# A change to a kernel

A Trainium2 kernel in raw Bass. Each change is traced through the code before it is run; then its result is given, and at the end why.

## The inputs

From the reference program:

~~~python
D_MODEL = 1024
BATCH = 1
SEQ = 1024
DEPTH = 1
DEC_BATCH = 1
DEC_SEQ = 32
PAST_LEN = 256
CHUNK = 64
N_META = 16
HEAD_DIM = 64
A_HEADS = 8
A_KV_HEADS = 2
A_GROUP = A_HEADS // A_KV_HEADS
A_WINDOW = 128
A_WIN_CHUNKS = A_WINDOW // CHUNK
B_HEADS = 8
SB_BLOCK = 128
ROPE_THETA = 10000.0
N_GROUPS = 4
EXPERTS_PER_GROUP = 8
N_EXPERTS = N_GROUPS * EXPERTS_PER_GROUP
TOP_K = 2
D_EXPERT = 512
MOE_BLOCK = 128
LN_EPS = 1e-5
NEG_INF = -1e30
ALPHA = (2 * DEPTH) ** 0.25
BETA_INIT = (8 * DEPTH) ** -0.25
A_Q = A_HEADS * HEAD_DIM
A_KV = A_KV_HEADS * HEAD_DIM
B_W = B_HEADS * HEAD_DIM
OFF_QA = 0
OFF_KA = OFF_QA + A_Q
OFF_VA = OFF_KA + A_KV
OFF_QB = OFF_VA + A_KV
OFF_KB = OFF_QB + B_W
OFF_VB = OFF_KB + B_W
OFF_GA = OFF_VB + B_W
OFF_GB = OFF_GA + D_MODEL
IN_W = OFF_GB + D_MODEL
kernel_name = 'hybrid_swa_sink_stickbreak_hmoe_stream'
~~~

The reference program's inputs, by name, type and shape:

~~~text
x_prompt: float32 [1, 1024, 1024]
x_sample: float32 [1, 32, 1024]
cache_a_k: float32 [1, 1, 128, 2, 64]
cache_a_v: float32 [1, 1, 128, 2, 64]
cache_b_k: float32 [1, 1, 256, 8, 64]
cache_b_v: float32 [1, 1, 256, 8, 64]
meta_tokens: float32 [16, 1024]
w_in: float32 [1, 1024, 4352]
attn_sinks: float32 [1, 8]
w_oa: float32 [1, 512, 1024]
w_ob: float32 [1, 512, 1024]
w_out: float32 [1, 1024, 1024]
ln1_g: float32 [1, 1024]
ln1_b: float32 [1, 1024]
w_router_group: float32 [1, 1024, 4]
b_router_group: float32 [1, 4]
w_router_expert: float32 [1, 1024, 32]
b_router_expert: float32 [1, 32]
w_gate: float32 [1, 32, 1024, 512]
w_up: float32 [1, 32, 1024, 512]
w_down: float32 [1, 32, 512, 1024]
ln2_g: float32 [1, 1024]
ln2_b: float32 [1, 1024]
~~~

## The kernel

This version passes the check below. Parts that the changes do not touch are left out, as marked.

~~~python
from contextlib import ExitStack
import concourse.bass as bass
from concourse import mybir
ALU = mybir.AluOpType
ACT = mybir.ActivationFunctionType
AX = mybir.AxisListType
F32 = mybir.dt.float32
F32R = mybir.dt.float32r
I32 = mybir.dt.int32
U32 = mybir.dt.uint32
P = 128
D = 1024
SEQ, DEC, META, PAST = 1024, 32, 16, 256
TOK = SEQ + DEC + META
LIVE = SEQ + DEC
SAM, MET = SEQ, SEQ + DEC
KD = D // P
# ... lines 18 to 22 left out
NE, NG, EPG = 32, 4, 8
DE = 512
MAXBLK = NE + 2 * LIVE // P
# ... lines 26 to 31 left out
NCH = 18
# ... lines 33 to 53 left out
NUNIT = len(UNITS)
UPP = NUNIT // PAIRS
BW = META + 3 * P
# ... lines 57 to 61 left out
def closes(n):
    return n == NUNIT or UNITS[n][2] == 0
# ... lines 64 to 73 left out
NGATE = 2 * KD
NTHIRD = 3 * NGATE
# ... lines 76 to 79 left out
GATE_OF = {n: gates_by(n) - 1 for n in range(NUNIT) if gates_by(n) > gates_by(n - 1)}
# ... lines 81 to 83 left out
NTL = NT + 1
NR = NG + NE
# ... lines 86 to 92 stand in the diff
YB = 5
HH = DE // 2
# ... lines 95 to 97 left out
K_IOTA = K_SMASK + NH * DEC
K_TOK = K_IOTA + MAXBLK + 1
K_HALF = K_TOK + NTL
K_N = K_HALF + 1
def rows_of(t):
    return P if t < NT else DEC
def build(nc, io):
    with ExitStack() as ctx:
# ... lines 106 to 108 left out
        h_rows = nc.dram_tensor("h_rows", [LIVE, D], F32, kind="Internal").ap()
        gates = nc.dram_tensor("gates", [KD, P, 2, LIVE], F32, kind="Internal").ap()
        y_rows = nc.dram_tensor("y_rows", [MAXBLK * P, D], F32, kind="Internal").ap()
        class Region:
            def __init__(self, base):
                self.at = base
            def take(self, name, shape, dt=F32):
                n = 4
                for k in shape[1:]:
                    n *= k
                t = nc.alloc_sbuf_tensor_at(name, shape, dt, offset=self.at)
                self.at += (n + 31) // 32 * 32
                assert self.at <= limit, (name, self.at, limit)
                return t
            def split(self, name, shape):
                hi = self.take(name + "_hi", shape, F32R)
                raw = nc.alloc_sbuf_tensor_at(name + "_raw", shape, F32, offset=self.at)
                return raw, hi, self.take(name + "_lo", shape, F32R)
        ps = ctx.enter_context(nc.psum_tensor("ps", [P, 8, 512], F32))
        keep = Region((nc.sbuf_base + 31) // 32 * 32)
        const = keep.take("const", [P, K_N])
        ident, ntri, nones, sup, ones, blkmask, rot = (const[:, k:k + P] for k in range(0, 7 * P, P))
# ... lines 131 to 133 left out
        iota = const[:, K_IOTA:K_IOTA + MAXBLK + 1]
        sinks = keep.take("sinks", [P, NH])
        sinks_s = keep.take("sinks_s", [P, 2])
        base = keep.at
# ... lines 138 to 183 left out
        nc_u = work - NCH * TOK * 4
# ... lines 185 to 198 left out
        r = Region(base)
        oraw, ohi, olo = r.split("wout", [P, KD, D])
# ... lines 201 to 206 stand in the diff
        ms_hi = [r.take(f"ms_hi{n}", [P, KD, P], F32R) for n in range(2)]
        ms_lo = [r.take(f"ms_lo{n}", [P, KD, P], F32R) for n in range(2)]
        xn = [r.take(f"xn{n}", [P, D]) for n in range(2)]
        hT = r.take("hT", [P, KD, P])
# ... lines 211 to 219 stand in the diff
        g2 = r.take("g2", [P, D])
        b2 = r.take("b2", [P, D])
        wr = r.take("wr", [P, KD, NR])
# ... lines 223 to 241 stand in the diff
        tile_i = r.take("tile_i", [P, NTL, 2], I32)
# ... lines 243 to 254 stand in the diff
        ydest = r.take("ydest", [P, NTL, 2], I32)
        scratch_end = r.at
# ... lines 257 to 271 left out
        yb = r.take("yb", [P, D])
        assert r.at <= work - 2 * 4096 - 64
# ... lines 274 to 280 stand in the diff
        sems = {}
        def s(name):
            if name not in sems:
                sems[name] = sem(name)
            return sems[name]
# ... lines 286 to 293 left out
        def _(sp):
            for k in range(KD):
                sp.dma_start(xraw[:, k, :], io["xT"][:, k, :]).then_inc(s(f"k_in{k}"), 16)
                if k < 2:
                    sp.dma_start(wraw[k][:], io["w_u"][CHUNKS[k]]).then_inc(s(f"w_in{k}"), 16)
            sp.dma_start(const[:], io["const"]).then_inc(s("const_in"), 16)
            sp.dma_start(cos[:], io["cos"]).then_inc(s("const_in"), 16)
            sp.dma_start(sin[:], io["sin"]).then_inc(s("const_in"), 16)
# ... lines 302 to 338 left out
            for f in range(NTHIRD - LATE):
                put_gate(f)
                c, j = f // 3, f % 3
                if j == 2 and c + 2 < NGATE:
                    sp.dma_start(graw[c % 2][:], io["w_mix"][(c + 2) // 2, c % 2]).then_inc(s(f"gate_in{c % 2}"), 16)
                if 0 <= f // 3 < (MAXBLK - NE) // 2 and f % 3 == 1:
                    g = NE + 2 * (f // 3)
                    sp.dma_start(y_rows[P * g:P * g + 2 * P, :].rearrange("(b p) d -> p b d", p=P),
                                 as_f32(xh[:, 0:1, 0:D]).to_broadcast([P, 2, D])).then_inc(s("stored"), 16)
# ... lines 348 to 355 left out
            for k in range(KD):
                sp.dma_start(oraw[:, k, :], io["w_out"][k]).then_inc(s(f"k_in{k}"), 16)
# ... lines 358 to 361 left out
                    take_gates(k + 2)
            sp.wait_ge(s("x_mm"), 3 * KD)
# ... lines 364 to 393 stand in the diff
                for n in range(3):
                    for q in range(2):
                        sp.wait_ge(s(f"w_used{n}"), 2 * b - 1 + q)
                        load_piece(e, n, q)
            for t in range(NTL):
                M = rows_of(t)
                sp.wait_ge(s("out_done"), t + 1)
                sp.dma_start(io["y"][P * t:P * t + M, :], on[t % 2][0:M, :]).then_inc(s(f"y_out{t % 2}"), 16)
# ... lines 402 to 407 left out
        def _(pe):
# ... lines 409 to 643 left out
            def s_values():
# ... lines 645 to 647 left out
                for a in range(2):
                    rows = slice(HD * a, HD * a + HD)
                    for m in range(PAIRS):
                        h = 2 * m + a
                        o = ps[rows, OUT_B, DEC * m:DEC * m + DEC]
                        for k, v in enumerate((cv_b[:, 0, HD * h:HD * h + HD], cv_b[:, 1, HD * h:HD * h + HD],
                                               vall_m[:, m, rows], vall_s[:, m, rows])):
                            at = P * (4 * a + k) + DEC * m
# ... lines 656 to 709 left out
            for i in range(KD):
                for j in range(3):
# ... lines 712 to 732 stand in the diff
                    last = pe.matmul(ps[0:M, 6, 0:NR], hT[:, k, 0:M], wr[:, k, :], start=k == 0, stop=k == KD - 1)
                last.then_inc(s("r_mm"), 1)
# ... lines 735 to 740 stand in the diff
                    later.insert(0, (seen[b], t0))
                last = pe.matmul(o, sup, chosen[:, t0:t1, :].rearrange("p t e -> p (t e)"), start=True,
                                 stop=not later, skip_group_check=True)
                for n, (x, t) in enumerate(later):
                    last = pe.matmul(o[:, NE * (t - t0):].rearrange("p (t e) -> p t e", e=NE), ones,
                                     x.rearrange("p (o e) -> p o e", o=1).to_broadcast([P, t1 - t, NE]), start=False,
                                     stop=n == len(later) - 1, skip_group_check=True)
                last.then_inc(s("r_pos"), 1)
            def fill_tokens(n0, n1):
                for n in range(n0, n1):
                    M = rows_of(n // 2)
                    pe.wait_ge(s("r_onehot"), n + 1)
                    pe.matmul(ps[:, 7, 0:NCOL], at_slot[n % RING][0:M, :], at_col[n % RING][0:M, :], start=n == 0,
                              stop=n == 2 * NTL - 1, skip_group_check=True).then_inc(s("r_filled"), 1)
            pe.wait_ge(s("m_read"), 3 * KD + 2)
            for t in range(NTL):
                M, n = rows_of(t), t % 2
                pe.wait_ge(s("ms_split"), t + 1)
                if t >= 2:
                    pe.wait_ge(s("r_added"), t - 1)
# ... lines 761 to 787 stand in the diff
                    last = pe.transpose(ps[:, 2 + k // 4, P * (k % 4):P * (k % 4) + P], xg[:, P * k:P * k + P], ident)
# ... lines 789 to 836 left out
        def _(act):
# ... lines 838 to 988 left out
            def hT_drain(t):
                M = rows_of(t)
                act.wait_ge(s("hT_tr"), t + 1)
                if t:
                    act.wait_ge(s("r_mm"), t)
                for c in range(2):
                    act.activation(hT[:, 4 * c:4 * c + 4, 0:M],
                                   ps[:, 4 + c, :].rearrange("p (k m) -> p k m", k=4)[:, :, 0:M], ACT.Copy
                                   ).then_inc(s("hT_out"), 1)
            def normalise(n, M, x):
                act.wait_ge(s("rstd"), 2 * n + 2)
                act.activation(x, x, ACT.Identity, bias=mv[n % 2][0:M, 5:6], scale=mv[n % 2][0:M, 4:5]
                               ).then_inc(s("normed"), 1)
            def route_exp(b):
                t0, t1 = BATCH[b]
                act.wait_ge(s("r_less"), b + 1)
                act.activation(gexp[:, t0:t1, :], gd[:, t0:t1, :], ACT.Exp).then_inc(s("r_exp"), 1)
                act.wait_ge(s("r_gap"), b + 1)
                act.activation(second[:, t0:t1, :], gap[:, t0:t1, :], ACT.Exp).then_inc(s("r_exp"), 1)
            act.wait_ge(s("m_out"), 3 * KD + 1)
            ms_round(0)
            for t in range(NTL):
                if t + 1 < NTL:
# ... lines 1012 to 1021 stand in the diff
                for c in range(2):
                    act.activation(yb[:, 512 * c:512 * c + 512], ps[:, 5 + c, :], ACT.Copy).then_inc(s("y_read"), 1)
                act.wait_ge(s("y_read"), 2 * done)
                act.dma_start(y_rows[bass.ds(P * (done - 1), P), :], yb[:]).then_inc(s("rows_out"), 16)
            def round_third(n, e, pieces=range(4)):
                for q in pieces:
                    if q % 2 == 0:
                        act.wait_ge(s(E_IN[n][q // 2]), E_IN_BEFORE[n][q // 2] + 16 * e + 16)
                    c = slice(PIECE * q, PIECE * q + PIECE)
                    act.activation(e_hi[n][:, c], e_raw[n][:, c], ACT.Copy).then_inc(s("d_hi" if n == 2 else "e_hi"), 1)
# ... lines 1032 to 1059 left out
            def more_blocks(e, b):
                last = act.value_load(last_blk[0:1, bass.ds(e, 1)], min_val=0, max_val=MAXBLK - 1)
                with act.If(last > b):
                    with act.Fori(b + 1, last + 1) as more:
                        drain_y(more)
                        silu(0, more)
                        round_h(0, more)
# ... lines 1067 to 1075 stand in the diff
            act.wait_ge(s("plan"), 3)
            more_blocks(0, 0)
# ... lines 1078 to 1094 left out
        def _(dve):
            steps = [0]
            def link(ins):
                steps[0] += 1
                ins.then_inc(s("dve_step"), 1)
                dve.wait_ge(s("dve_step"), steps[0])
# ... lines 1101 to 1207 left out
            def sticks(n):
# ... lines 1209 to 1212 left out
                if not opens(n):
                    dve.wait_ge(s("b_scan"), 2 * n)
                    first = BW - width(n - 1)
# ... lines 1216 to 1228 left out
                dve.tensor_tensor(wgt[n % 2][:, :, 0:W], x[:, :, BW + 1 - W:BW + 1], x[:, :, BW - W:BW],
                                  ALU.subtract).then_inc(s("b_w"), 1)
            def drain_of(n):
                p, i, lo, hi = UNITS[n]
                tile = NT * p + i
                dve.wait_ge(s("b_pv"), n + 1)
                dve.tensor_copy(U[:, C_QB + p, P * i:P * i + P], ps[:, OUT_B, 0:P]).then_inc(s("b_out"), 1)
# ... lines 1236 to 1244 left out
            for n in range(NUNIT + 1):
                sticks(n)
# ... lines 1247 to 1257 stand in the diff
                dve.wait_ge(s("mix_hi"), i + 1)
                dve.tensor_tensor(mlo[i % 2][:], mraw[i % 2][:], as_f32(mhi[i % 2][:]), ALU.subtract
# ... lines 1260 to 1266 left out
            def mix_of(i, j):
# ... lines 1268 to 1270 left out
                if q == 0:
                    dve.wait_ge(s("gate_mm"), NTHIRD)
# ... lines 1273 to 1280 left out
                dve.tensor_tensor(mT[:, i, cols], mixa[:], mixb[:], ALU.add).then_inc(s("m_out"), 1)
            for i in range(KD):
                for j in range(3):
# ... lines 1284 to 1286 left out
                    if j == 1:
                        dve.wait_ge(s("o_hi"), i + 1)
                        dve.tensor_tensor(olo[:, i, :], oraw[:, i, :], as_f32(ohi[:, i, :]), ALU.subtract
# ... lines 1290 to 1295 stand in the diff
                dve.tensor_tensor(ms_lo[n][:, :, 0:M], mT[:, :, P * t:P * t + M], as_f32(ms_hi[n][:, :, 0:M]),
                                  ALU.subtract).then_inc(s("ms_split"), 1)
            def stats(n, M, x):
# ... lines 1299 to 1304 left out
                dve.tensor_scalar(v[:, 2:3], v[:, 1:2], EPS, None, ALU.add).then_inc(s("var_out"), 1)
                dve.tensor_scalar(v[:, 3:4], v[:, 0:1], -1.0, None, ALU.mult).then_inc(s("var_out"), 1)
            def norm1(t):
                M, n = rows_of(t), t % 2
                h = hkeep[0:M, t, :]
                dve.wait_ge(s("o_mm"), t + 1)
                dve.wait_ge(s(f"xn_in{n}"), 16 * (t // 2) + 16)
                dve.scalar_tensor_tensor(out=halves(h), in0=halves(xn[n][0:M, :]), scalar=ALPHA,
                                         in1=ps[0:M, 2 * n:2 * n + 2, :], op0=ALU.mult, op1=ALU.add
# ... lines 1314 to 1325 stand in the diff
                link(dve.tensor_reduce(out, m, AX.X, ALU.max))
                return order
            def route(b):
                t0, t1 = BATCH[b]
                T, t = t1 - t0, slice(t0, t1)
                dve.wait_ge(s("r_read"), t1)
# ... lines 1332 to 1353 left out
                dve.tensor_reduce(gap[:, t, :], ed2[:, 0:T, :], AX.X, ALU.max).then_inc(s("r_gap"), 1)
                dve.wait_ge(s("r_gap"), b + 1)
                link(dve.tensor_tensor(ed2[:, 0:T, :], ed2[:, 0:T, :], gap[:, t, :].to_broadcast([P, T, EPG]),
                                       ALU.subtract))
                order = first_top(erank[:, t, 1:2], em[:, 0:T, :], ed2[:, 0:T, :], EPG, T)
# ... lines 1359 to 1367 stand in the diff
                if b:
                    link(dve.tensor_reduce(seen[b + 1][:], chosen[:, t, :].rearrange("p t e -> p e t"), AX.X, ALU.add))
                    dve.tensor_tensor(seen[b + 1][:], seen[b + 1][:], seen[b][:], ALU.add).then_inc(s("r_chosen"), 1)
# ... lines 1371 to 1377 left out
            def place(b):
                t0, t1 = BATCH[b]
                T, t = t1 - t0, slice(t0, t1)
                at = ps[:, 6, PLACES:PLACES + NE * T].rearrange("p (t o e) -> p t o e", t=T, o=1)
                dve.wait_ge(s("r_pos"), b + 1)
                dve.tensor_tensor(posx[:, 0:T], onehot[:, t], at.to_broadcast([P, T, 2, NE]), ALU.mult
                                  ).then_inc(s("r_loc"), 1)
                dve.wait_ge(s("r_loc"), b + 1)
                link(dve.tensor_reduce(loc[:, t, :], posx[:, 0:T], AX.X, ALU.add))
# ... lines 1387 to 1394 stand in the diff
                for n in range(n0, n1):
# ... lines 1396 to 1406 stand in the diff
                dve.wait_ge(s("r_exp"), 2 * b + 2)
                link(dve.tensor_reduce(gsum[:, t, :], gexp[:, t, :], AX.X, ALU.add))
                link(dve.scalar_tensor_tensor(out=eden[:, t, :], in0=second[:, t, :], scalar=1.0, in1=gsum[:, t, :],
# ... lines 1410 to 1467 stand in the diff
                        dve.wait_ge(s("d_hi"), 4 * e + (q + 1))
                    else:
                        dve.wait_ge(s("e_hi"), 8 * e + (4 * n + q + 1))
# ... lines 1471 to 1476 stand in the diff
                    dve.wait_ge(s("hb_tr"), 2 * (b - 1) + (half + 1))
# ... lines 1478 to 1480 left out
            def rest_x(b):
                for c in range(2):
                    dve.wait_ge(s("xb_hi"), 2 * b + (c + 1))
                    dve.tensor_tensor(xb_lo[:, 4 * c:4 * c + 4, :], ps[:, 2 + c, :].rearrange("p (k m) -> p k m", k=4),
                                      as_f32(xb_hi[:, 4 * c:4 * c + 4, :]), ALU.subtract
                                      ).then_inc(s("xb_split"), 1)
# ... lines 1487 to 1503 left out
            def more_blocks(e, b):
                last = dve.value_load(last_blk[0:1, bass.ds(e, 1)], min_val=0, max_val=MAXBLK - 1)
                with dve.If(last > b):
                    with dve.Fori(b + 1, last + 1) as more:
                        hidden(0, more, False)
                        rest_h(0, more)
# ... lines 1510 to 1524 stand in the diff
                b = dve.value_load(last_blk[0:1, bass.ds(e - 1, 1)], min_val=0, max_val=MAXBLK - 2) + 1
                new_expert(b, e)
# ... lines 1527 to 1533 stand in the diff
            link(dve.tensor_reduce(yfirst[:], own, AX.X, ALU.add))
            dve.tensor_tensor(ydest[:].rearrange("p t k -> p (t k)"), yfirst[:], loc[:].rearrange("p t k -> p (t k)"),
                              ALU.add).then_inc(s("ydest"), 1)
# ... lines 1537 to 1542 stand in the diff
            for t in range(NTL):
                M, n = rows_of(t), t % YB
# ... lines 1545 to 1555 left out
        def _(pool):
            pool.wait_ge(s("rope_done"), 3 * NROPE)
            pool.tensor_copy(qas_s[:], U[:, C_QA:C_QA + 4, SAM:MET]).then_inc(s("as_staged"), 1)
            for i in range(NT):
                pool.wait_ge(s("a_qhi"), i + 1)
                pool.tensor_tensor(qal[i % 2][:], U[:, C_QA:C_QA + 4, P * i:P * i + P], as_f32(qah[i % 2][:]),
                                   ALU.subtract).then_inc(s("a_qlo"), 1)
# ... lines 1563 to 1569 left out
            def rstd(n, M):
                v = mv[n % 2][0:M]
                pool.wait_ge(s("var_out"), 2 * n + 2)
                pool.tensor_tensor(v[:, 4:5], v[:, 2:3], const[0:M, K_HALF:K_HALF + 1], ALU.pow
                                   ).then_inc(s("rstd"), 1)
                pool.wait_ge(s("rstd"), 2 * n + 1)
# ... lines 1576 to 1581 stand in the diff
                h = hkeep[0:M, t, :]
                rstd(t, M)
                gain(t, h, g1[0:M, :])
                pool.wait_ge(s("gained"), t + 1)
                pool.tensor_tensor(h, h, b1[0:M, :], ALU.add).then_inc(s("h_done"), 1)
            pool.wait_ge(s("rows_out"), 16 * NTL)
            def step(count):
                pool.wait_ge(s("pool_step"), count)
                pool.tensor_tensor(tick[:], zero[0:1, :], zero[0:1, :], ALU.add).then_inc(s("pool_step"), 1)
            def fetch(b, first):
                if not first:
                    column = pool.value_load(blk_i[0:1, 1, bass.ds(b, 1)], min_val=0, max_val=NE * NTL - 1)
# ... lines 1594 to 1601 stand in the diff
                                        in_offset=bass.IndirectOffsetOnAxis(ap=idx[:, 0:1], axis=0)
                                        ).then_inc(s("x_got"), 16)
            def more_blocks(e, b):
                last = pool.value_load(last_blk[0:1, bass.ds(e, 1)], min_val=0, max_val=MAXBLK - 1)
# ... lines 1606 to 1613 stand in the diff
            with pool.Fori(1, NE) as e:
                b = pool.value_load(last_blk[0:1, bass.ds(e - 1, 1)], min_val=0, max_val=MAXBLK - 2) + 1
# ... lines 1616 to 1618 left out
            pool.wait_ge(s("rows_out"), 16 * NTL + 16 * nb)
# ... lines 1620 to 1638 left out
def constants(np):
# ... lines 1640 to 1654 left out
    const = np.concatenate([np.asarray(c, np.float32) for c in cols], axis=1)
# ... lines 1656 to 1660 left out
def lay_out(np, x):
    a = {k: np.asarray(v) for k, v in x.items()}
    const, cos, sin = constants(np)
# ... lines 1664 to 1683 left out
    for k in ("ln1_g", "ln1_b", "ln2_g", "ln2_b"):
# ... lines 1685 to 1691 stand in the diff
    moe[:, 0:2] = gu.transpose(1, 4, 3, 2, 0, 5).reshape(NE, 2, P, GC)
# ... lines 1693 to 1696 left out
def kernel(**inputs):
# ... lines 1698 to 1702 left out
    io = {k: nc.dram_tensor(k, v.shape, mybir.dt.from_np(v.dtype), kind="ExternalInput").ap()
          for k, v in arrays.items()}
    for k, shape in _OUTS.items():
        io[k] = nc.dram_tensor(k, shape, F32, kind="ExternalOutput").ap()
# ... lines 1707 to 1714 left out
    return tuple(np.ascontiguousarray(x) for x in out)
~~~

## The check

Each version is built for the chip and then run in the instruction-level simulator with its race detector on. The run must end, and the outputs must be finite and agree with the reference within bounds. A version can fail by a data race, a semaphore race, a deadlock, NaN or inf, wrong values, a read of memory that it has not written, or a refusal by the build. The simulator fills memory that was never written with NaN and refuses most reads of bytes that still belong to an earlier tile.

## Change 1, to the kernel above

~~~diff
--- before.py
+++ after.py
@@ -86,7 +86,8 @@
 GC = KD * DE
 SILU_SET = "silu_and_others"
 NCOL = NE * NTL
-BATCH = [(0, 4), (4, 7), (7, NTL)]
+BATCH = [(0, 4), (4, 6), (6, NTL)]
+TB = 4
 RING = 4
 PLACES = 64
 PIECE = GC // 4
@@ -201,6 +202,11 @@
         mixa = r.take("mixa", [P, TW])
         mixb = r.take("mixb", [P, TW])
         assert r.at <= nc_u
+        r = Region(base + 2 * 4 * KD * D)
+        lg = r.take("lg", [P, NTL, NR])
+        elm = r.take("elm", [P, TB, NG, EPG])
+        seen = [r.take(f"seen{n}", [P, NE]) for n in range(len(BATCH) + 1)]
+        assert r.at <= nc_u
         r = Region(nc_u)
         hkeep = r.take("hkeep", [P, NTL, D])
         moe_small = r.at
@@ -211,9 +217,9 @@
         g1 = r.take("g1", [P, D])
         assert r.at <= work
         tokens = r.take("tokens", [P, NCOL], I32)
+        ring_at = r.at
         at_col = [r.take(f"at_col{n}", [P, NCOL]) for n in range(RING)]
         count = r.take("count", [P, NCOL])
-        seen = [r.take(f"seen{n}", [P, NE]) for n in range(len(BATCH) + 1)]
         assert r.at <= work
         r = Region(after_m)
         b1 = r.take("b1", [P, D])
@@ -223,19 +229,21 @@
         rbias = r.take("rbias", [P, NR])
         bn = r.take("bn", [P, 2, 6])
         mv = [r.take(f"mv{n}", [P, 6]) for n in range(2)]
-        lg = r.take("lg", [P, NTL, NR])
+        gcol = r.take("gcol", [P, KD])
+        bcol = r.take("bcol", [P, KD])
+        wsum = r.take("wsum", [P, NR])
+        wbias = r.take("wbias", [P, NR])
+        shift = r.take("shift", [P, NR])
         falling = r.take("falling", [P, EPG])
-        gtop, elow, etop, e2top, gsum, eden = (r.take(n, [P, NTL, 1]) for n in ("gtop", "elow", "etop", "e2top", "gsum",
-                                                                               "eden"))
+        gtop, elow, etop, gsum, eden, gap, second = (r.take(n, [P, NTL, 1]) for n in
+                                                     ("gtop", "elow", "etop", "gsum", "eden", "gap", "second"))
         gd, gm, gsel, gexp = (r.take(n, [P, NTL, NG]) for n in ("gd", "gm", "gsel", "gexp"))
-        elm = r.take("elm", [P, 4, NG, EPG])
-        ed, em, ed2 = (r.take(n, [P, 4, EPG]) for n in ("ed", "em", "ed2"))
-        eoh = r.take("eoh", [P, 4, 2, EPG])
+        ed, em, ed2 = (r.take(n, [P, TB, EPG]) for n in ("ed", "em", "ed2"))
+        eoh = r.take("eoh", [P, TB, 2, EPG])
         erank = r.take("erank", [P, NTL, 2])
-        gap, second = (r.take(n, [P, NTL, 1]) for n in ("gap", "second"))
         onehot = r.take("onehot", [P, NTL, 2, NE])
         chosen = r.take("chosen", [P, NTL, NE])
-        posx = r.take("posx", [P, 4, 2, NE])
+        posx = r.take("posx", [P, TB, 2, NE])
         exk = r.take("exk", [P, NTL, 2])
         loc = r.take("loc", [P, NTL, 2])
         prow = r.take("prow", [P, NTL, 2])
@@ -243,12 +251,14 @@
         tile_f = r.take("tile_f", [P, NTL, 2])
         slot = r.take("slot", [P, NTL, 2])
         colx = r.take("colx", [P, NTL, 2])
+        slot_at = r.at
         at_slot = [r.take(f"at_slot{n}", [P, P]) for n in range(RING)]
         cnt_i = r.take("cnt_i", [P, NE], I32)
         nblk = r.take("nblk", [P, NE])
-        cum = [r.take("cum", [P, NE])]
+        total = r.take("total", [P, NE])
         first_row = r.take("first_row", [P, NE])
-        blk = r.take("blk", [1, 4, MAXBLK + 1])
+        reach = r.take("reach", [P, NE])
+        blk = r.take("blk", [P, 4])
         blk_i = r.take("blk_i", [1, 2, MAXBLK + 1], I32)
         last_blk = r.take("last_blk", [1, NE], I32)
         yfirst = r.take("yfirst", [P, 2 * NTL])
@@ -274,7 +284,7 @@
         idx = nc.alloc_sbuf_tensor_at("idx", [P, 1], I32, offset=scratch_end)
         tick = nc.alloc_sbuf_tensor_at("tick", [1, 1], F32, offset=scratch_end + 32)
         assert scratch_end + 64 <= limit
-        cmp = nc.alloc_sbuf_tensor_at("cmp", [P, NTL * 2 * NE * 3], F32, offset=r.at)
+        cmp = nc.alloc_sbuf_tensor_at("cmp", [P, NTL * 2 * NE], F32, offset=r.at)
         r = Region(base)
         yg = [[r.take(f"yg{n}{k}", [P, D]) for k in range(2)] for n in range(YB)]
         on = [r.take(f"on{n}", [P, D]) for n in range(2)]
@@ -364,30 +374,37 @@
             sp.wait_ge(s("m_out"), 3 * KD + 1)
             for n in range(2):
                 sp.dma_start(xn[n][:], io["x_nat"][P * n:P * n + P, :]).then_inc(s(f"xn_in{n}"), 16)
-            for dst, src in ((rbias, "b_r"), (g1, "ln1_g"), (b1, "ln1_b"), (g2, "ln2_g"), (b2, "ln2_b")):
-                sp.dma_start(dst[:], io[src].partition_broadcast(P)).then_inc(s("ln_in"), 16)
-            sp.dma_start(wr[:], io["w_r"]).then_inc(s("ln_in"), 16)
-            sp.dma_start(count[:], io["count"].partition_broadcast(P)).then_inc(s("ln_in"), 16)
-            for t in range(NTL):
-                M = rows_of(t)
-                sp.wait_ge(s("h_done"), t + 1)
-                sp.dma_start(h_rows[P * t:P * t + M, :], hkeep[0:M, t, :]).then_inc(s("rows_out"), 16)
-                if t + 2 < NTL:
-                    M2 = rows_of(t + 2)
-                    sp.dma_start(xn[t % 2][0:M2, :], io["x_nat"][P * (t + 2):P * (t + 2) + M2, :]
-                                 ).then_inc(s(f"xn_in{t % 2}"), 16)
+            for dst, src in ((g1, "ln1_g"), (b1, "ln1_b")):
+                sp.dma_start(dst[:], io[src].partition_broadcast(P)).then_inc(s("ln1_in"), 16)
+            sp.dma_start(wr[:], io["w_r"]).then_inc(s("wr_in"), 16)
+            sp.dma_start(rbias[:], io["b_r"].partition_broadcast(P)).then_inc(s("wr_in"), 16)
+            for dst, src in ((g2, "ln2_g"), (b2, "ln2_b")):
+                sp.dma_start(dst[:], io[src].partition_broadcast(P)).then_inc(s("ln2_in"), 16)
             def load_piece(e, n, q):
                 c = slice(2 * PIECE * q, 2 * PIECE * q + 2 * PIECE)
                 src = io["w_moe"][bass.ds(e, 1), n, :, c].rearrange("a p c -> (a p) c")
                 sp.dma_start(e_raw[n][:, c], src).then_inc(s(E_IN[n][q]), 16)
+            def put_rows(t):
+                M = rows_of(t)
+                sp.wait_ge(s("h_done"), t + 1)
+                sp.dma_start(h_rows[P * t:P * t + M, :], hkeep[0:M, t, :]).then_inc(s("rows_out"), 16)
+            for t in range(NTL - 2):
+                M = rows_of(t + 2)
+                sp.wait_ge(s("r_added"), t + 1)
+                sp.dma_start(xn[t % 2][0:M, :], io["x_nat"][P * (t + 2):P * (t + 2) + M, :]).then_inc(s(f"xn_in{t % 2}"), 16)
+                if t:
+                    put_rows(t - 1)
             sp.wait_ge(s("ms_hi"), NTL)
             sp.wait_ge(s("ms_split"), NTL)
             for q in range(2):
                 load_piece(0, 2, q)
+            put_rows(NTL - 3)
             sp.wait_ge(s("o_mm"), NTL)
             for n in range(2):
                 for q in range(2):
                     load_piece(0, n, q)
+            put_rows(NTL - 2)
+            put_rows(NTL - 1)
             sp.wait_ge(s("plan"), 3)
             with sp.Fori(1, NE) as e:
                 b = sp.value_load(last_blk[0:1, bass.ds(e - 1, 1)], min_val=0, max_val=MAXBLK - 2) + 1
@@ -712,21 +729,33 @@
                     mix_third(i, j)
             def turn_rows(t):
                 M = rows_of(t)
-                pe.wait_ge(s("h_done"), t + 1)
+                pe.wait_ge(s("r_added"), t + 1)
                 if t:
                     pe.wait_ge(s("hT_out"), 2 * t)
                 for k in range(KD):
                     last = pe.transpose(ps[:, 4 + k // 4, P * (k % 4):P * (k % 4) + M],
                                         hkeep[0:M, t, P * k:P * k + P], ident[0:M, 0:M])
                 last.then_inc(s("hT_tr"), 1)
+            def turn_gains():
+                pe.wait_ge(s("ln1_in"), 16 * 2)
+                for n, g in enumerate((g1, b1)):
+                    for k in range(KD):
+                        last = pe.transpose(ps[:, 6 + n, k:k + 1], g[0:1, P * k:P * k + P], ident[0:1, 0:1])
+                last.then_inc(s("gain_tr"), 1)
+            def route_sums():
+                pe.wait_ge(s("wr_gain"), 2)
+                for n, w in enumerate((wr, at_col[0][:].rearrange("p (k c) -> p k c", k=KD))):
+                    for k in range(KD):
+                        last = pe.matmul(ps[:, 6 + n, 0:NR], ones, w[:, k, :], start=k == 0, stop=k == KD - 1)
+                last.then_inc(s("wr_sum"), 1)
             def route_logits(t):
                 M = rows_of(t)
                 pe.wait_ge(s("hT_out"), 2 * t + 2)
                 if t == 0:
-                    pe.wait_ge(s("ln_in"), 16 * 7)
+                    pe.wait_ge(s("wr_read"), 2)
                 if t:
                     pe.wait_ge(s("r_read"), t)
-                done = sum(t >= t1 for _, t1 in BATCH)
+                done = (t >= 5) + (t >= 7)
                 if done:
                     pe.wait_ge(s("r_loc"), done)
                 for k in range(KD):
@@ -735,6 +764,7 @@
             def route_places(b):
                 t0, t1 = BATCH[b]
                 o = ps[:, 6, PLACES:PLACES + NE * (t1 - t0)]
+                pe.wait_ge(s("r_read"), t1 + 1 if b < 2 else t1)
                 pe.wait_ge(s("r_chosen"), b + 1)
                 later = [(chosen[:, t, :], t + 1) for t in range(t0, t1 - 1)]
                 if b:
@@ -761,27 +791,36 @@
                 for k in range(KD):
                     if t == 0:
                         pe.wait_ge(s("o_split"), k + 1)
-                    elif k == 3 and t in (6, 7):
-                        fill_tokens(4 * (t - 6), 4 * (t - 5))
-                    elif k == 4 and t in (5, 8):
-                        route_places((t - 5) // 3)
-                    elif k == 7:
+                    elif k == 0 and t == 1:
+                        turn_gains()
+                    elif k == 1 and t == 8:
+                        fill_tokens(4, 8)
+                    elif k == 2:
                         turn_rows(t - 1)
+                    elif k == 3 and t == 7:
+                        fill_tokens(0, 4)
+                    elif k == 4 and t == 1:
+                        route_sums()
+                    elif k == 4 and t in (6, 8):
+                        route_places((t - 6) // 2)
+                    elif k == 6:
+                        route_logits(t - 1)
                     for c in range(2):
                         o, cols = ps[0:M, 2 * n + c, :], slice(512 * c, 512 * c + 512)
                         pe.matmul(o, ms_hi[n][:, k, 0:M], ohi[:, k, cols], start=k == 0, stop=False)
                         pe.matmul(o, ms_hi[n][:, k, 0:M], olo[:, k, cols], start=False, stop=False)
                         last = pe.matmul(o, ms_lo[n][:, k, 0:M], ohi[:, k, cols], start=False, stop=k == KD - 1)
                 last.then_inc(s("o_mm"), 1)
-                if t:
-                    route_logits(t - 1)
+            turn_rows(NTL - 1)
             fill_tokens(8, 12)
-            turn_rows(NTL - 1)
-            fill_tokens(12, 14)
             route_logits(NTL - 1)
             route_places(2)
             pe.matmul(ps[:, 0, 0:NE], ones, seen[3][:], start=True, stop=True).then_inc(s("r_count"), 1)
-            fill_tokens(14, 18)
+            fill_tokens(12, 18)
+            pe.wait_ge(s("blk_done"), 1)
+            for n in range(2):
+                last = pe.transpose(ps[0:1, 1, P * n:P * n + P], blk[:, 2 * n:2 * n + 1], ident)
+            last.then_inc(s("blk_tr"), 1)
             def turn_x(b):
                 pe.wait_ge(s("x_got"), 16 * b + 16)
                 for k in range(KD):
@@ -1012,10 +1051,9 @@
                     ms_round(t + 1)
                 if t:
                     hT_drain(t - 1)
-                normalise(t, rows_of(t), hkeep[0:rows_of(t), t, :])
-                if t in (5, 8):
-                    route_exp((t - 5) // 3)
-            hT_drain(NTL - 1)
+                    normalise(t - 1, rows_of(t - 1), hkeep[0:rows_of(t - 1), t - 1, :])
+                if t in (6, 8):
+                    route_exp((t - 6) // 2)
             def drain_y(done):
                 act.wait_ge(s("w_used2"), 2 * done)
                 act.wait_ge(s("rows_out"), 16 * (NTL - 1) + 16 * done)
@@ -1067,9 +1105,13 @@
                         silu(1, more)
                         round_x(more + 1)
                         round_h(1, more)
-            for n in (2, 0, 1):
-                round_third(n, 0)
+            round_third(2, 0)
+            hT_drain(NTL - 1)
+            normalise(NTL - 1, rows_of(NTL - 1), hkeep[0:rows_of(NTL - 1), NTL - 1, :])
+            round_third(0, 0)
+            round_third(1, 0, range(2))
             route_exp(2)
+            round_third(1, 0, range(2, 4))
             act.preload_act_table_set(SILU_SET)
             round_x(0)
             new_expert(0, 0, True)
@@ -1247,11 +1289,11 @@
                 if n == 0:
                     gate_rest(0)
                     gate_rest(1)
+                if n >= 2 and closes(n - 2):
+                    drain_of(n - 2)
                 if n % UPP == UPP - 2 and n < NUNIT - UPP:
                     stage_rest(n // UPP + 1)
-                if n >= 2 and closes(n - 2):
-                    drain_of(n - 2)
-                if n in GATE_OF and GATE_OF[n] % 3 == 1 and 3 < GATE_OF[n] < NTHIRD - 3:
+                if n in GATE_OF and GATE_OF[n] % 3 == 2 and GATE_OF[n] > 3:
                     gate_rest(GATE_OF[n] // 3 + 1)
             drain_of(NUNIT - 1)
             def mix_rest(i):
@@ -1290,6 +1332,12 @@
                                           ).then_inc(s("o_split"), 1)
             dve.wait_ge(s("m_out"), 3 * KD + 1)
             link(dve.memset(lg[:], 0.0))
+            for k in range(EPG):
+                last = dve.memset(falling[:, k:k + 1], float(EPG - k))
+            link(last)
+            for k in range(0, NCOL, 48):
+                last = dve.tensor_scalar(count[:, k:k + 48], iota[:, 0:48], float(k), None, ALU.add)
+            link(last)
             def ms_rest(t):
                 M, n = rows_of(t), t % 2
                 dve.wait_ge(s("ms_hi"), t + 1)
@@ -1314,12 +1362,32 @@
                                          ).then_inc(s("r_added"), 1)
                 dve.wait_ge(s("r_added"), t + 1)
                 stats(t, M, h)
+            def gain_routes():
+                dve.wait_ge(s("wr_in"), 16 * 2)
+                dve.wait_ge(s("gain_tr"), 1)
+                for n, c in enumerate((gcol, bcol)):
+                    last = dve.tensor_copy(c[:], ps[:, 6 + n, 0:KD])
+                link(last)
+                for x, c, n in ((at_col[0][:].rearrange("p (k c) -> p k c", k=KD), bcol, 1), (wr, gcol, 2)):
+                    dve.tensor_tensor(x[:], wr[:], c[:].rearrange("p (k o) -> p k o", o=1).to_broadcast([P, KD, NR]),
+                                      ALU.mult).then_inc(s("wr_gain"), 1)
+                    dve.wait_ge(s("wr_gain"), n)
+            def take_sums():
+                dve.wait_ge(s("wr_sum"), 1)
+                dve.tensor_copy(wsum[:], ps[:, 6, 0:NR]).then_inc(s("wr_read"), 1)
+                dve.tensor_tensor(wbias[:], ps[:, 7, 0:NR], rbias[:], ALU.add).then_inc(s("wr_read"), 1)
+                dve.wait_ge(s("wr_read"), 2)
             def take_logits(t):
                 M = rows_of(t)
+                v = mv[t % 2][0:M]
+                dve.wait_ge(s("rstd"), 2 * t + 2)
+                if t:
+                    dve.wait_ge(s("r_read"), t)
+                link(dve.scalar_tensor_tensor(out=shift[0:M, :], in0=wsum[0:M, :], scalar=v[:, 5:6], in1=wbias[0:M, :],
+                                              op0=ALU.mult, op1=ALU.add))
                 dve.wait_ge(s("r_mm"), t + 1)
-                dve.tensor_tensor(lg[0:M, t, :], ps[0:M, 6, 0:NR], rbias[0:M, :], ALU.add).then_inc(s("r_read"), 1)
-            def spread(x, shape):
-                return x.to_broadcast(shape)
+                dve.scalar_tensor_tensor(out=lg[0:M, t, :], in0=ps[0:M, 6, 0:NR], scalar=v[:, 4:5], in1=shift[0:M, :],
+                                         op0=ALU.mult, op1=ALU.add).then_inc(s("r_read"), 1)
             def first_top(out, m, diff, n, T):
                 order = falling[:, EPG - n:EPG].rearrange("p (o c) -> p o c", o=1).to_broadcast([P, T, n])
                 link(dve.scalar_tensor_tensor(out=m, in0=diff, scalar=0.0, in1=order, op0=ALU.is_equal, op1=ALU.mult))
@@ -1359,9 +1427,10 @@
                 link(dve.tensor_tensor(eoh[:, 0:T, 1, :], order, erank[:, t, 1:2].to_broadcast([P, T, EPG]),
                                        ALU.is_equal))
                 for k in range(2):
-                    link(dve.tensor_tensor(
+                    last = dve.tensor_tensor(
                         onehot[:, t, k, :].rearrange("p t (g e) -> p t g e", g=NG), mine,
-                        eoh[:, 0:T, k, :].rearrange("p t (o e) -> p t o e", o=1).to_broadcast([P, T, NG, EPG]), ALU.mult))
+                        eoh[:, 0:T, k, :].rearrange("p t (o e) -> p t o e", o=1).to_broadcast([P, T, NG, EPG]), ALU.mult)
+                link(last)
                 dve.tensor_tensor(chosen[:, t, :], onehot[:, t, 0, :], onehot[:, t, 1, :], ALU.add
                                   ).then_inc(s("r_all"), 1)
                 dve.wait_ge(s("r_all"), b + 1)
@@ -1387,8 +1456,8 @@
                 link(dve.tensor_copy(tile_i[:, t, :], loc[:, t, :]))
                 link(dve.tensor_scalar(tile_i[:, t, :], tile_i[:, t, :], 7, None, ALU.arith_shift_right))
                 link(dve.tensor_copy(tile_f[:, t, :], tile_i[:, t, :]))
-                link(dve.scalar_tensor_tensor(out=slot[:, t, :], in0=tile_f[:, t, :], scalar=-float(P), in1=loc[:, t, :],
-                                              op0=ALU.mult, op1=ALU.add))
+                dve.scalar_tensor_tensor(out=slot[:, t, :], in0=tile_f[:, t, :], scalar=-float(P), in1=loc[:, t, :],
+                                         op0=ALU.mult, op1=ALU.add)
                 link(dve.scalar_tensor_tensor(out=colx[:, t, :], in0=exk[:, t, :], scalar=float(NTL),
                                               in1=tile_f[:, t, :], op0=ALU.mult, op1=ALU.add))
             def mark(n0, n1):
@@ -1396,11 +1465,12 @@
                     t, k, M = n // 2, n % 2, rows_of(n // 2)
                     if n >= RING:
                         dve.wait_ge(s("r_filled"), n - RING + 1)
-                    dve.tensor_scalar(at_slot[n % RING][0:M, :], count[0:M, 0:P], slot[0:M, t, k:k + 1], None,
-                                      ALU.is_equal)
-                    dve.tensor_scalar(at_col[n % RING][0:M, :], count[0:M, :], colx[0:M, t, k:k + 1],
-                                      const[0:M, K_TOK + t:K_TOK + t + 1], ALU.is_equal, ALU.mult
-                                      ).then_inc(s("r_onehot"), 1)
+                    dve.tensor_tensor(at_slot[n % RING][0:M, :], count[0:M, 0:P],
+                                      slot[0:M, t, k:k + 1].to_broadcast([M, P]), ALU.is_equal)
+                    dve.scalar_tensor_tensor(out=at_col[n % RING][0:M, :], in0=count[0:M, :],
+                                             scalar=colx[0:M, t, k:k + 1],
+                                             in1=const[0:M, K_TOK + t:K_TOK + t + 1].to_broadcast([M, NCOL]),
+                                             op0=ALU.is_equal, op1=ALU.mult).then_inc(s("r_onehot"), 1)
             def weights(b):
                 t0, t1 = BATCH[b]
                 t = slice(t0, t1)
@@ -1410,58 +1480,6 @@
                                               op0=ALU.add, op1=ALU.mult))
                 link(dve.reciprocal(prow[:, t, 0:1], eden[:, t, :]))
                 link(dve.tensor_tensor(prow[:, t, 1:2], prow[:, t, 0:1], second[:, t, :], ALU.mult))
-            ms_rest(0)
-            for t in range(NTL):
-                if t + 1 < NTL:
-                    ms_rest(t + 1)
-                if t == 0:
-                    dve.wait_ge(s("ln_in"), 16 * 7)
-                    for k in range(EPG):
-                        last = dve.memset(falling[:, k:k + 1], float(EPG - k))
-                    link(last)
-                if t in (5, 8):
-                    place((t - 5) // 3)
-                norm1(t)
-                if t:
-                    take_logits(t - 1)
-                if t in (4, 7):
-                    route((t - 4) // 3)
-                if t in (5, 8):
-                    mark(*((0, 4) if t == 5 else (8, 14)))
-                    weights((t - 5) // 3)
-                if t == 6:
-                    mark(4, 8)
-            take_logits(NTL - 1)
-            route(2)
-            place(2)
-            mark(14, 18)
-            dve.wait_ge(s("r_count"), 1)
-            link(dve.tensor_scalar(cnt_i[:], ps[:, 0, 0:NE], float(P - 1), None, ALU.add))
-            link(dve.tensor_scalar(cnt_i[:], cnt_i[:], 7, None, ALU.arith_shift_right))
-            link(dve.tensor_copy(nblk[:], cnt_i[:]))
-            link(dve.tensor_scalar(nblk[:], nblk[:], 1.0, None, ALU.max))
-            total = cum[0]
-            link(dve.tensor_tensor_scan(total[:], ones[:, 0:NE], nblk[:], 0.0, ALU.mult, ALU.add))
-            dve.wait_ge(s("r_filled"), 2 * NTL)
-            dve.tensor_copy(tokens[:], ps[:, 7, 0:NCOL]).then_inc(s("tokens"), 1)
-            dve.tensor_scalar(last_blk[:], total[0:1, :], -1.0, None, ALU.add).then_inc(s("plan"), 1)
-            NB1 = MAXBLK + 1
-            cells = cmp[0:1, 0:NB1 * NE].rearrange("p (b e) -> p b e", e=NE)
-            link(dve.tensor_tensor(cells, total[0:1, :].rearrange("p (o e) -> p o e", o=1).to_broadcast([1, NB1, NE]),
-                                   iota[0:1, :].rearrange("p (b o) -> p b o", o=1).to_broadcast([1, NB1, NE]),
-                                   ALU.is_le))
-            link(dve.tensor_reduce(blk[:, 0, :], cells, AX.X, ALU.add))
-            link(dve.tensor_tensor(cells, cells,
-                                   nblk[0:1, :].rearrange("p (o e) -> p o e", o=1).to_broadcast([1, NB1, NE]),
-                                   ALU.mult))
-            link(dve.tensor_reduce(blk[:, 1, :], cells, AX.X, ALU.add))
-            link(dve.tensor_scalar(blk[:, 0, :], blk[:, 0, :], float(NE - 1), None, ALU.min))
-            link(dve.tensor_tensor(blk[:, 2, :], iota[0:1, :], blk[:, 1, :], ALU.subtract))
-            link(dve.scalar_tensor_tensor(out=blk[:, 3, :], in0=blk[:, 0, :], scalar=float(NTL),
-                                          in1=blk[:, 2, :], op0=ALU.mult, op1=ALU.add))
-            dve.tensor_copy(blk_i[:, 0, :], blk[:, 0, :]).then_inc(s("plan"), 1)
-            dve.tensor_scalar(blk_i[:, 1, :], blk[:, 3, :], float(NE * NTL - 1), None, ALU.min
-                              ).then_inc(s("plan"), 1)
             def rest_third(n, e, pieces=range(4)):
                 for q in pieces:
                     if n == 2:
@@ -1471,6 +1489,60 @@
                     c = slice(PIECE * q, PIECE * q + PIECE)
                     dve.tensor_tensor(e_lo[n][:, c], e_raw[n][:, c], as_f32(e_hi[n][:, c]), ALU.subtract
                                       ).then_inc(s("d_split" if n == 2 else "e_split"), 1)
+            ms_rest(0)
+            for t in range(NTL):
+                if t + 1 < NTL:
+                    ms_rest(t + 1)
+                if t == 1:
+                    take_sums()
+                if t == 6:
+                    place(0)
+                    mark(0, 4)
+                if t == 7:
+                    mark(4, 8)
+                if t == 8:
+                    place(1)
+                    mark(8, 12)
+                norm1(t)
+                if t == 0:
+                    gain_routes()
+                if t:
+                    take_logits(t - 1)
+                if t in (4, 6):
+                    route((t - 4) // 2)
+                if t == 7:
+                    weights(0)
+            dve.wait_ge(s("rstd"), 2 * NTL)
+            rest_third(2, 0, range(2))
+            take_logits(NTL - 1)
+            route(2)
+            place(2)
+            mark(12, 18)
+            dve.wait_ge(s("r_filled"), 2 * NTL)
+            dve.tensor_copy(idx[:, 0:1], ps[:, 7, 0:1]).then_inc(s("idx_set"), 1)
+            dve.tensor_copy(tokens[:], ps[:, 7, 0:NCOL]).then_inc(s("tokens"), 1)
+            dve.wait_ge(s("r_count"), 1)
+            link(dve.tensor_scalar(cnt_i[:], ps[:, 0, 0:NE], float(P - 1), None, ALU.add))
+            link(dve.tensor_scalar(cnt_i[:], cnt_i[:], 7, None, ALU.arith_shift_right))
+            link(dve.tensor_copy(nblk[:], cnt_i[:]))
+            link(dve.tensor_scalar(nblk[:], nblk[:], 1.0, None, ALU.max))
+            link(dve.tensor_tensor_scan(total[:], ones[:, 0:NE], nblk[:], 0.0, ALU.mult, ALU.add))
+            dve.tensor_scalar(last_blk[:], total[0:1, :], -1.0, None, ALU.add).then_inc(s("plan"), 1)
+            here = const[:, K_TOK:K_TOK + 1]
+            link(dve.tensor_tensor(reach[:], total[:], here.to_broadcast([P, NE]), ALU.is_le))
+            link(dve.tensor_reduce(blk[:, 0:1], reach[:], AX.X, ALU.add))
+            link(dve.tensor_tensor(reach[:], reach[:], nblk[:], ALU.mult))
+            link(dve.tensor_reduce(blk[:, 1:2], reach[:], AX.X, ALU.add))
+            link(dve.tensor_scalar(blk[:, 0:1], blk[:, 0:1], float(NE - 1), None, ALU.min))
+            link(dve.tensor_tensor(blk[:, 3:4], here, blk[:, 1:2], ALU.subtract))
+            dve.scalar_tensor_tensor(out=blk[:, 2:3], in0=blk[:, 0:1], scalar=float(NTL), in1=blk[:, 3:4], op0=ALU.mult,
+                                     op1=ALU.add).then_inc(s("blk_done"), 1)
+            rest_third(0, 0, range(2))
+            dve.wait_ge(s("blk_tr"), 1)
+            dve.tensor_copy(blk_i[:, 0, :], ps[0:1, 1, 0:MAXBLK + 1]).then_inc(s("plan"), 1)
+            dve.tensor_scalar(blk_i[:, 1, :], ps[0:1, 1, P:P + MAXBLK + 1], float(NE * NTL - 1), None, ALU.min
+                              ).then_inc(s("plan"), 1)
+            rest_third(0, 0, range(2, 4))
             def hidden(half, b, first):
                 dve.wait_ge(s("silu"), 2 * b + (half + 1))
                 if not first:
@@ -1510,15 +1582,15 @@
                         hidden(1, more, False)
                         rest_x(more + 1)
                         rest_h(1, more)
-            rest_third(2, 0)
-            rest_third(0, 0)
+            rest_x(0)
             rest_third(1, 0)
-            rest_x(0)
+            rest_third(2, 0, range(2, 4))
             hidden(0, 0, True)
             rest_h(0, 0)
             hidden(1, 0, True)
             rest_x(1)
             rest_h(1, 0)
+            weights(1)
             weights(2)
             more_blocks(0, 0)
             with dve.Fori(1, NE) as e:
@@ -1527,7 +1599,7 @@
                 more_blocks(e, b)
             link(dve.tensor_tensor(first_row[:], total[:], nblk[:], ALU.subtract))
             link(dve.tensor_scalar(first_row[:], first_row[:], float(P), None, ALU.mult))
-            own = cmp[:, 0:NTL * 2 * NE].rearrange("p (a e) -> p a e", e=NE)
+            own = cmp[:].rearrange("p (a e) -> p a e", e=NE)
             link(dve.tensor_tensor(own, onehot[:].rearrange("p t k e -> p (t k) e"),
                                    first_row[:].rearrange("p (o e) -> p o e", o=1).to_broadcast([P, 2 * NTL, NE]),
                                    ALU.mult))
@@ -1537,6 +1609,8 @@
             def shift2(t):
                 M, n = rows_of(t), t % 2
                 dve.wait_ge(s("gained"), NTL + t + 1)
+                if t == 0:
+                    dve.wait_ge(s("ln2_in"), 16 * 2)
                 if t >= 2:
                     dve.wait_ge(s(f"y_out{n}"), 16 * (t // 2))
                 dve.tensor_tensor(on[n][0:M, :], yg[t % YB][0][0:M, :], b2[0:M, :], ALU.add).then_inc(s("out_done"), 1)
@@ -1576,6 +1650,8 @@
                 pool.tensor_tensor(v[:, 5:6], v[:, 3:4], v[:, 4:5], ALU.mult).then_inc(s("rstd"), 1)
             def gain(n, x, g):
                 pool.wait_ge(s("normed"), n + 1)
+                if n in (0, NTL):
+                    pool.wait_ge(s("ln2_in" if n else "ln1_in"), 16 * 2)
                 pool.tensor_tensor(x, x, g, ALU.mult).then_inc(s("gained"), 1)
             for t in range(NTL):
                 M = rows_of(t)
@@ -1594,8 +1670,7 @@
                     pool.wait_ge(s("x_got"), 16 * b)
                     pool.wait_ge(s("xb_tr"), b)
                     step(2 * b)
-                pool.tensor_copy(idx[:], tokens[:, 0:1] if first else tokens[:, bass.ds(column, 1)]
-                                 ).then_inc(s("idx_set"), 1)
+                    pool.tensor_copy(idx[:], tokens[:, bass.ds(column, 1)]).then_inc(s("idx_set"), 1)
                 pool.wait_ge(s("idx_set"), b + 1)
                 step(2 * b + 1)
                 pool.indirect_dma_start(out=xg[:], out_offset=None, in_=h_rows,
@@ -1606,8 +1681,8 @@
                 with pool.If(last > b):
                     with pool.Fori(b + 1, last + 1) as more:
                         fetch(more + 1, False)
+            fetch(0, True)
             pool.wait_ge(s("tokens"), 1)
-            fetch(0, True)
             pool.wait_ge(s("plan"), 3)
             fetch(1, False)
             more_blocks(0, 0)
@@ -1685,7 +1760,6 @@
         d[k] = a[k][0]
     d["w_r"] = np.concatenate([a["w_router_group"][0], a["w_router_expert"][0]], axis=1
                               ).reshape(KD, P, NR).transpose(1, 0, 2)
-    d["count"] = np.arange(NCOL, dtype=np.float32)
     d["b_r"] = np.concatenate([a["b_router_group"][0], a["b_router_expert"][0]])
     gu = np.stack([a["w_gate"][0], a["w_up"][0]]).reshape(2, NE, KD, P, 2, HH)
     moe = np.empty((NE, 3, P, GC), np.float32)
~~~

### Trace

1. Hunks in order.
 - BATCH becomes (0,4),(4,6),(6,9), with TB 4.
 - lg, elm and seen move to base+64 KiB.
 - ring_at, slot_at, gcol, bcol, wsum, wbias, shift, total and reach are new; blk shrinks to [P,4] and cmp shrinks.
 - SP: ln_in splits into ln1_in, wr_in and ln2_in; xn reloads wait on r_added; put_rows is spread out.
 - PE: turn_rows waits on r_added; turn_gains and route_sums use banks 6 and 7; places, fills and logits are rescheduled; blk is transposed into bank 1.
 - ACT: normalise runs one tile late; round_third(2,0) precedes the last hT_drain.
 - DVE: drain_of and gate_rest move; count is computed; gain_routes, take_sums and a new take_logits appear; rest_third is split; the plan is rebuilt; idx is set for block 0.
 - Pool: gain waits on ln1_in/ln2_in; fetch(0) no longer copies idx. The host drops "count".

2. Space. The after_m region loses lg (1296), elm (512), e2top (64) and about 750 bytes of blk. It gains gcol and bcol (64), three 160-byte buffers (480) and reach (128), so it shrinks. The moved set is 1296+512+4*128 = 2320 bytes, placed where mixa starts, since `oraw, ohi, olo` take 2*32 KiB from base. mixa and mixb are DVE-only, and the lg memset follows `dve.wait_ge(s("m_out"), 3 * KD + 1)`. Could expert 0's buffers cover lg while route(2) runs? Their layout is left out. They cannot cross hkeep at nc_u, and nc_u sits only a little above base+64 KiB: 33 KiB of mT, 75 KiB of U and roughly 23 KiB of small buffers stand below the limit. A fifth 16 KiB buffer does not appear to fit in the hole.

3. count. `count[:, k:k + 48]` runs for k=0,48,...,240, six writes covering NCOL=288. MAXBLK = 32+16 = 48, so iota has 49 columns. The values match the removed arange, and `link(last)` orders them.

4. Router algebra. The rows turned are now raw h, so logits must equal rstd*(h·gw) - mean*rstd*sum(gw) + b·w + bias. gcol comes from g1 in bank 6 and bcol from b1 in bank 7. at_col[0] gets wr*bcol (8*36 = 288 columns, an exact fit), and only after wr_gain 1 is wr overwritten by wr*gcol. route_sums puts sum(gw) in bank 6 and sum(bw) in bank 7. take_logits uses v[:,5] = -mean*rstd with wsum and v[:,4] with the product. The formula agrees, and w_r's reshape puts d=128k+p at [p,k], the same as the transposed gains.

5. First PE trip, t=1. k=0: turn_gains waits on ln1_in 32. k=2: turn_rows(0) waits on r_added 1. k=4: route_sums waits on wr_gain 2. k=6: route_logits(0) waits on wr_read 2. DVE t=0: ms_rest(1), norm1(0), gain_routes (gain_tr 1). DVE t=1: ms_rest(2), which needs ms_hi 3 from ACT t=1, whose buffer was freed by o_mm 1; then take_sums. No cycle arises. DVE reads bank 6/7 columns before wr_gain, and PE rewrites them after it. The next bank 6 write follows wr_read 2.

6. hkeep. normalise(0) rewrites the tile PE transposes. ACT issues it after `act.wait_ge(s("hT_tr"), t + 1)` in hT_drain(0), so the reads have ended. rstd orders it after the DVE statistics. Reuse of mv two tiles later against ACT's late read depends on the opening lines of stats, which are left out.

7. Middle trips. DVE t=4 runs route(0) with r_read 4. PE t=6 k=4: route_places(0) waits on r_read 5 and r_chosen 1, both reached by DVE t=5. k=6: route_logits(5) waits on r_loc 1, given by place(0) before norm1(6). DVE t=7: mark(4,8) waits on r_filled 1..4, from PE t=7 k=3 with r_onehot 4 already set. PE t=8: k=1 fills 4..7 on r_onehot 8; k=4 places batch 1 on r_read 7 and r_chosen 2; k=6 waits on r_loc 2. mark(8,12) waits on r_filled 8. ACT's route_exp(0) at t=6 meets the r_less and r_gap from t=4, and weights(0) at t=7 meets r_exp 2.

8. Tail. PE: turn_rows(8) waits on r_added 9; fill(8,12); route_logits(8) waits on hT_out 18. ACT gets there after round_third(2,0), whose DMA SP issues after ms_hi 9 and ms_split 9. SP's earlier waits reach only r_added 7 and h_done 6. DVE's rstd 18 needs Pool past gain(7), hence normalise(7) inside ACT t=8; that holds. DVE then needs d_hi 2, already coming. mark(12,18): n=12 needs r_filled 9, and n=16 needs 13, which PE gives after the r_count matmul. No deadlock.

9. Does round_third(2,0) write e_hi[2] while PE still reads wout for tile 8? ACT no longer waits on anything after o_mm 9. Placement is left out. The e_raw[2] load waits only on the ms rounds, so it lies over mT, whose 33792 bytes hold two 16 KiB buffers. A clash is possible but not shown.

10. Plan. here = const column K_TOK is taken as p. total<=p summed gives the expert of block p; column 3 is p minus the blocks before it; column 2 is expert*NTL plus that. Transposes of [128,1] give [1,128] in bank 1 at offsets 0 and 128, ordered by blk_done and blk_tr. DVE reads bank 1 after one half of e_split is given, but PE's block 0 also needs xb_split, from rest_x(0) later on DVE; PE's lines there are left out.

11. idx. DVE casts ps[:,7,0:1] after r_filled 18 and gives idx_set 1. Pool, having skipped its copy, waits on idx_set 1. Block 1's copy waits on x_got 16 and tokens, then gives 2. Counts match. DVE may read PSUM; Pool never does here.

12. Order of e_split: n=0 q 0..3, then n=1. d_split is separate. ACT gives e_hi in the same order. route_exp(2) between the pieces waits on r_less 3 and r_gap 3, which DVE gives without any e_hi. Holds.

13. Unlinked slot, onehot and gcol writes each precede a linked write on DVE; the Trainium skill's PSUM page calls that queue strict FIFO, so the later completion covers them. mark's new operands are fp32 broadcasts within SBUF, with legal shapes.

14. gate_rest. The old values 4..43 gave gates 2..15. The new `% 3 == 2 and > 3` gives 5..44 for gates 2..15, and 47 would give gate 16. SP stores only NTHIRD - LATE thirds in this loop, so 47 looks absent if LATE is at least 1, while 44 must be present. The definitions are left out; this stays an open risk. drain_of before stage_rest only reorders work whose b_pv comes from units two back.

15. Weighing. No printed line yields a failure. The riskiest new access is at_col[0] serving as gain scratch plus banks 6/7, closed by wr_gain, wr_sum and wr_read. The leftovers are the unseen layout and the gate bounds. The forecast is that the version passes.

Verdict before the run: it passes the check (chance of passing: 77 in 100).

### Result

The version passed the check. It also gave the right result on a Trainium2 chip.

## Why change 1 passed

A near version failed with a data race:

~~~text
RaceCondition: Single-core race (core 0)
WRITE(shift_164) without proper synchronization with prior op READ(shift_164) which is DVE instruction #959, but this WRITE is only synchronized with DVE instructions through #958.
[cut]
~~~

From that version to this one:

~~~diff
--- before.py
+++ after.py
@@ -1382,4 +1382,6 @@
                 v = mv[t % 2][0:M]
                 dve.wait_ge(s("rstd"), 2 * t + 2)
+                if t:
+                    dve.wait_ge(s("r_read"), t)
                 link(dve.scalar_tensor_tensor(out=shift[0:M, :], in0=wsum[0:M, :], scalar=v[:, 5:6], in1=wbias[0:M, :],
                                               op0=ALU.mult, op1=ALU.add))
~~~

`shift` is a single buffer. Each `take_logits` writes it with a linked op, then reads it in the op that writes `lg` and gives `r_read`, which has no link. The next call rewrites it.

Inside the loop, `norm1` stands between two calls. Its wait `dve.wait_ge(s("r_added"), t + 1)` is on a later DVE op, and so covers the older read. The bare pair is at the end: `take_logits(7)` in trip 8, then `take_logits(NTL - 1)`. Between them stand `dve.wait_ge(s("rstd"), 2 * NTL)`, which proves only the statistics taken before `take_logits(7)`, and `rest_third(2, 0, range(2))`, whose `d_split` DVE does not wait on. Tile 8's 32 rows overlap tile 7's 128.

`if t: dve.wait_ge(s("r_read"), t)` closes it: at t=8 it waits for 8, given by the read in `take_logits(7)`. The near version lacks only these lines. Its message names a WRITE of `shift_164` against DVE #959, with synchronisation only through #958. Likely #959 is that read and #958 the linked `shift` write before it.

The deciding rule comes from the message: on VectorE a same-engine overwrite needs an awaited completion at or past the read, or an explicit drain after it. The PSUM page calls VectorE's queue strict FIFO, and the VectorE page measures stale data only for read-after-write. Harm on a chip from the near version was not run.

The trace in hindsight. No single step decided it; steps 4 to 8 and 11 closed the counted hand-offs. The pass was reached without the real risk: step 4 checked the algebra of `shift`, but no step asked about rewriting it, and step 13's list of unlinked DVE ops omits its reader.

Step 10 is false at "one half of e_split is given": `rest_third(0, 0, range(2))` gives 2 of expert 0's 8.

Steps 2, 6, 9, 10 and 14 rested on left-out lines. The pass settles in the simulator that expert 0's buffers cause no clash with `lg` or `wout`, that `mv` reuse is ordered and that the gate bounds hold.

To carry over. When a change adds one scratch buffer rewritten on every call on VectorE, find for each rewrite an awaited completion at or past the last read, or an explicit drain after it, and check separately the final call after the loop, where the loop's other waits are gone.
